# A change to a kernel

A Trainium2 kernel in Tile. Each change is traced through the code before it is run; then its result is given, and at the end why.

## The inputs

From the reference program:

~~~python
D_MODEL = 1024
BATCH = 1
SEQ = 256
DEPTH = 2
MEM_LEN = 256
N_BRANCHES = 4
MIX_WIDTH = D_MODEL // N_BRANCHES
HEAD_DIM = 64
MIX_HEADS = MIX_WIDTH // HEAD_DIM
NSA_CMP_LEN = 32
NSA_CMP_STRIDE = 16
NSA_SLC_LEN = 64
NSA_TOP_N = 8
NSA_WINDOW = 512
Q_BLOCK = 128
FORCE_BONUS = 1e4
N_BUCKETS = 32
MAX_DISTANCE = 128
RET_CHUNK = 128
ROPE_BASE = 10000.0
RET_NORM_EPS = 1e-5
RWKV_DECAY_LORA = 32
RWKV_AAA_LORA = 32
RWKV_GATE_LORA = 64
RWKV_GN_EPS = 64e-5
RWKV_SIZES = (MIX_WIDTH, MIX_WIDTH, MIX_WIDTH, RWKV_DECAY_LORA, RWKV_AAA_LORA, RWKV_GATE_LORA)
RWKV_COLS = sum(RWKV_SIZES)
CONV_WIDTH = 3
XA_HEADS = 4
XA_HEAD_DIM = D_MODEL // XA_HEADS
D_FF = 4 * D_MODEL
IN_SIZES = (MIX_WIDTH, 6 * HEAD_DIM, 3 * MIX_HEADS, 4 * MIX_WIDTH, RWKV_COLS, 3 * MIX_WIDTH, N_BRANCHES * D_MODEL)
IN_COLS = sum(IN_SIZES)
RMS_EPS = 1e-6
NEG_INF = -1e30
DEPTH_2 = 1
D_MIX = D_MODEL
SB_HEAD_DIM = 64
D_SB = D_MIX // 2
SB_HEADS = D_SB // SB_HEAD_DIM
BLOCK_Q = 128
LRU_BLOCKS = 4
def setup_inputs(seed=0):
    out = dict(first_inputs(seed))
    for name, value in second_inputs(seed + 1).items():
        if name != "x":
            out[name + "_2"] = value
    return out
def setup_inputs(seed=0):
    import zlib
    import numpy as np
    out = dict(_drawn_inputs(seed))
    spreads = {}
    factors = {'nsa_cmp_pe': 4.692,
     'ret_norm_g': 5.121,
     'rwkv_w2': 3.081,
     'rwkv_a0': 2.768,
     'rwkv_k_k': 5.525,
     'rwkv_k_a': 4.495,
     'rwkv_ln_g': 5.468,
     'rwkv_ln_b': 5.367,
     'ln_xa_pre': 2.763,
     'ln_xa_post': 2.814,
     'ln_mlp_pre': 2.766,
     'ln_mlp_post': 2.922,
     'q_norm_g_2': 8.0,
     'k_norm_g_2': 6.375,
     'lru_conv_b_2': 6.573,
     'lru_wa_2': 2.692,
     'lru_ba_2': 22.869,
     'lru_bx_2': 8.0,
     'conf_dw_b_2': 5.305,
     'conf_ln_g_2': 4.628,
     'conf_ln_b_2': 64.0,
     'conf_pw_b_2': 6.47,
     'norm2_g_2': 4.125}
    for name, (base, spread) in spreads.items():
        noise = np.random.default_rng([zlib.crc32(name.encode()), seed]).standard_normal(out[name].shape)
        drawn = base * np.exp(spread * noise) if base else spread * noise
        out[name] = jnp.asarray(drawn.astype(out[name].dtype))
    for name, factor in factors.items():
        out[name] = (out[name] * factor).astype(out[name].dtype)
    return out
~~~

## The kernel

This version passes the check below. Parts that the changes do not touch are left out, as marked.

~~~python
import math
from contextlib import ExitStack, contextmanager
import numpy as np
import concourse.bass as bass
import concourse.tile as tile
from concourse import mybir
F32 = mybir.dt.float32
F32R = mybir.dt.float32r
AF = mybir.ActivationFunctionType
ALU = mybir.AluOpType
AX = mybir.AxisListType
PSUM = bass.MemoryType.PSUM
DRAM = bass.MemoryType.DRAM
P = 128
S = 256
D = 1024
KT = D // P
DEPTH = 2
H = 4
# ... lines 20 to 22 left out
OHW = 384
# ... lines 24 to 66 left out
def _constants():
# ... lines 68 to 102 left out
    row, col = t[:, None], a[None, :]
# ... lines 104 to 140 left out
def _pack(inp):
# ... lines 142 to 176 left out
    def fm(w):
        k, c = w.shape
        return w.reshape(k // P, P, c // P, P).transpose(2, 1, 0, 3).reshape(c // P, P, k // P * P)
    w_in = f["w_in"]
    wb, wg, wbr, wa, wa2 = [], [], [], [], []
    for l in range(DEPTH):
# ... lines 183 to 185 left out
        cols = np.concatenate([rk, w[:, 256:384], cv[:, 256:768], cv[:, 0:256], w[:, 652:1164],
                               w[:, 0:256], w[:, 384:448], w[:, 512:576]], axis=1)
        wb.append(fm(cols))
        g = fm(w[:, 3340:]).reshape(4, 8, P, 1024)
        br = np.stack([fm(f["w_branch"][l, m]) for m in range(4)])
        wg.append(g)
        wbr.append(br.reshape(4, 2, 4, P, 256).transpose(0, 1, 3, 2, 4).reshape(4, 2, P, 1024))
        vg = w[:, 1164:1676]
        wa.append(vg.reshape(4, 2, P, 512).transpose(0, 2, 1, 3).reshape(4, P, 1024))
        a2 = np.concatenate([w[:, 448:512], w[:, 576:640], w[:, 640:652]], axis=1)
        wa2.append(a2.reshape(2, 4, P, 140).transpose(0, 2, 1, 3).reshape(2, P, 560))
    out["win_b"] = np.stack(wb)
    out["win_g"] = np.stack(wg)
    out["w_br"] = np.stack(wbr)
    out["win_a"] = np.stack(wa)
    out["win_a2"] = np.stack(wa2)
    out["wq_b"] = np.stack([fm(f["xa_wq"][l]) for l in range(DEPTH)])
    out["wk_b"] = np.stack([fm(f["xa_wkv"][l][:, :D]) for l in range(DEPTH)])
# ... lines 204 to 210 stand in the diff
    out["cmpw"] = cw.reshape(DEPTH, P, 2 * 16 * 64)
    out["pe"] = f["nsa_cmp_pe"].reshape(DEPTH, 16, 2, 64).transpose(0, 2, 3, 1).reshape(DEPTH, P, 16)
    out["lora"] = np.concatenate([f["rwkv_w2"], f["rwkv_a2"], f["rwkv_g2"]], axis=1)
    out["posts"] = np.stack([f["ln_mix_post"], f["ln_xa_post"], f["ln_mlp_post"]], axis=1)
    out["rel_bias"] = f["rel_bias"]
    w2 = f["w_in_2"][0]
    out["w2_b"] = fm(w2[:, 1536:])
    out["w2_a"] = w2[:, :1536]
    bd = np.zeros((2, P, 2, P), np.float32)
    for n, nm in enumerate(("lru_wa_2", "lru_wx_2")):
# ... lines 221 to 225 left out
    out["rows2"] = np.concatenate([f["conf_ln_g_2"], f["conf_ln_b_2"], f["conf_pw_b_2"]], axis=1)[0]
# ... lines 227 to 233 left out
    rt = np.concatenate([f["router_coarse_2"][0], f["router_fine_2"][0]], axis=1)
    out["router"] = rt.reshape(8, P, 36).transpose(1, 0, 2).reshape(P, 288)
    out["eu"] = np.stack([f[nm][0].reshape(32, 4, 2, P, 512) for nm in ("exp_w_gate_2", "exp_w_up_2")], 2).transpose(
# ... lines 237 to 241 left out
class KB:
    def __init__(self, ctx, tc, A, out, dbg=None):
        self.ctx = ctx
        self.scope = 1
        self.tc, self.nc, self.A, self.out = tc, tc.nc, A, out
# ... lines 247 to 252 stand in the diff
        self.rawi = 0
        tp = lambda name, bufs, **k: ctx.enter_context(tc.tile_pool(name=name, bufs=bufs, **k))
        self.cp = tp("cp", 1)
# ... lines 256 to 258 left out
    def nm(self, s):
        self.uid += 1
        return f"{s}_{self.uid}"
# ... lines 262 to 268 left out
    def hT(self):
        return [self.hp.tile([P, 2048], F32R, tag="hT", name=self.nm("hT" + q), bufs=2) for q in "hl"]
    def fm(self, name, dt=F32):
        return self.fp.tile([P, 2048], dt, tag="fm", name=self.nm(name))
# ... lines 273 to 276 left out
    def t(self, name, n, dt=F32, bufs=2):
        if n <= 64:
            return self.tp_.tile([P, n], dt, tag=name, name=self.nm(name), bufs=bufs)
        if name[0] == "o" and name[1].isdigit():
            c = "oo"
        else:
            c = {"r_": "r", "ns": "n", "xa": "n", "gt": "g"}.get(name[:2], "m") + ("1" if n <= 256 else "2" if n <= 518 else "4")
# ... lines 284 to 288 left out
        return self.tp_.tile([P, w], dt, tag=c, name=self.nm(name), bufs=b)[:, :n]
    def ps(self, pool="A", name="ps"):
        if self.scope == 1 and pool == "A":
            pool = "RRRC"[self.acc % 4]
            self.acc += 1
        return self.psp[pool].tile(
            [P, 512], F32, tag="ps" + pool, name=self.nm(name))
    def V(self, name, i=0, n=1):
        o = VEC[name] + i
        return self.vec[:, o:o + n]
# ... lines 299 to 301 left out
    def load_cst(self, k, pool):
        t = pool.tile([P, _nc[k]], F32, tag="cst" + k, name="cst_" + k, bufs=1)
        self.nc.scalar.dma_start(t, self.A["cst_" + k])
        self.cst[k] = t
    def raw(self, src, n):
        if self.scope == 2:
            i = self.rawi
            self.rawi += 1
            if i % 2 == 0:
                self.half = self.wp.tile([P, 2048], F32, tag="raw", name=self.nm("raw"), bufs=NRAW2)
            t = self.half[:, i % 2 * 1024:(i % 2 + 1) * 1024]
            dst = t[:, :n]
            if len(src.shape) == 3:
                dst = dst.rearrange("p (a b) -> p a b", a=src.shape[1])
            self.nc.sync.dma_start(dst, src)
            return t
        i = self.rawi
        self.rawi = (i + 1) % sum(n for _, _, n in self.raws)
        for pool, tag, n_ in self.raws:
            if i < n_:
                break
            i -= n_
        t = pool.tile([P, 1024], F32, tag=tag, name=self.nm("raw"), bufs=n_)
        dst = t[:, :n]
        if len(src.shape) == 3:
            dst = dst.rearrange("p (a b) -> p a b", a=src.shape[1])
        self.nc.sync.dma_start(dst, src)
        return t
    def split(self, raw, n, home=None):
        if home:
            t = self.fm("late", F32R) if home == "f" else self.tp_.tile([P, 2048], F32R, tag="late", name=self.nm("late"),
                                                                        bufs=NLATE)
            hi, lo = t[:, 0:1024], t[:, 1024:]
        else:
            hi = self.hp.tile([P, 1024], F32R, tag="whi", name=self.nm("whi"))
            lo = self.hp.tile([P, 1024], F32R, tag="wlo", name=self.nm("wlo"))
        self.nc.scalar.activation(hi[:, :n], raw[:, :n], AF.Copy)
        self.nc.vector.tensor_tensor(lo[:, :n], raw[:, :n], hi[:, :n].bitcast(F32), op=ALU.subtract)
        return hi, lo
    def weights(self, src, n, home=None):
        return self.split(self.raw(src, n), n, home)
    def mm(self, out, lhsT, rhs, start, stop, **k):
        return self.nc.tensor.matmul(out, lhsT, rhs, start=start, stop=stop, **k)
# ... lines 345 to 353 left out
    def dense_a(self, outs, w, x, k, first, last, tiles=(0, 1)):
        wh, wl = w
        xh, xl = x
        for t in tiles:
            sh = xh[:, k * S + t * P: k * S + t * P + P]
            sl = xl[:, k * S + t * P: k * S + t * P + P]
            for (o, wo, n) in outs[t]:
                self.mm(o, sh, wh[:, wo:wo + n], first, False)
                self.mm(o, sh, wl[:, wo:wo + n], False, False)
            for (o, wo, n) in outs[t]:
                self.mm(o, sl, wh[:, wo:wo + n], False, last)
    def dense_a1024(self, src_k, x, nk, name, homes=(None,) * LATE):
        ps = [[self.ps("A", name) for _ in range(2)] for _ in range(2)]
# ... lines 367 to 379 left out
    def rsqrt(self, out, in_, n, scale, eps):
        self.nc.vector.tensor_scalar(out, in_, scale, eps, op0=ALU.mult, op1=ALU.add)
        self.nc.gpsimd.tensor_tensor(out, out, self.C("nhalf")[:, :n], op=ALU.pow)
    def to_fm(self, xn, gain, name, T=None):
        T = T or self.hT()
# ... lines 385 to 390 left out
        ps = self.ps(pool, name)
        for kk in range(2):
# ... lines 393 to 395 left out
        for kk in range(2):
# ... lines 397 to 403 left out
    def sumsq(self, x, ss, n):
        return self.sumsq_ps(x[:, n * 512:(n + 1) * 512], ss, n)
# ... lines 406 to 413 left out
    def prenorm(self, x, gain, name, sq=None, T=None):
        if sq is None:
            xn = self.fm(name + "n").rearrange("p (t d) -> p t d", t=2)
            xn = [xn[:, t] for t in range(2)]
        else:
            xn = [self.tp_.tile([P, D], F32, tag="xn", name=self.nm("xn"), bufs=2) for _ in range(2)]
        return self.to_fm(self.scaled(x, xn, sq), gain, name, T)
    def scaled(self, x, xn, sq=None):
        nc = self.nc
        xs = []
        for t in range(2):
            dst = xn[t]
            if sq is None:
                ss = self.cp.tile([P, 2], F32, tag="xsq", name=self.nm("xsq"), bufs=4)
                for n in range(2):
                    self.sumsq(x[t], ss, n)
            else:
                ss = sq[t]
# ... lines 432 to 441 left out
    def postnorm(self, ps, row, x):
        nc = self.nc
        sq = [self.cp.tile([P, 2], F32, tag="xsq", name=self.nm("xsq"), bufs=4) for _ in range(2)]
        self.last = None
        for t in range(2):
            ss = self.cp.tile([P, 2], F32, tag="po_ss", name=self.nm("po_ss"), bufs=4)
            g = []
            for n in range(2):
                i1 = self.sumsq_ps(ps[t][n], ss, n)
                gn = self.hp.tile([P, 512], F32, tag="pj", name=self.nm("pj"), bufs=2)
                i2 = nc.vector.tensor_tensor(gn, ps[t][n], row[:, n * 512:(n + 1) * 512], op=ALU.mult)
                g.append(gn)
            if t:
                self.last = i1.ins, i2.ins
                with self.behind():
                    self.sumsq(x[0], sq[0], 1)
            r = self.rstd(ss)
            for n in range(2):
                xv = x[t][:, n * 512:(n + 1) * 512]
                nc.vector.scalar_tensor_tensor(xv, g[n], r, xv, op0=ALU.mult, op1=ALU.add)
                if n == 0 or t:
                    self.sumsq(x[t], sq[t], n)
        return sq
    def post_a(self, ps, row):
        ss = self.cp.tile([P, 2], F32, tag="po_ss", name=self.nm("po_ss"), bufs=4)
        g = []
        for n in range(2):
            self.sumsq_ps(ps[n], ss, n)
            gn = self.hp.tile([P, 512], F32, tag="pj", name=self.nm("pj"), bufs=2)
            self.nc.vector.tensor_tensor(gn, ps[n], row[:, n * 512:(n + 1) * 512], op=ALU.mult)
            g.append(gn)
        return ss, g
    def post_b(self, x, ss, g):
        sq = self.cp.tile([P, 2], F32, tag="xsq", name=self.nm("xsq"), bufs=4)
        r = self.rstd(ss)
        for n in range(2):
            xv = x[:, n * 512:(n + 1) * 512]
            self.nc.vector.scalar_tensor_tensor(xv, g[n], r, xv, op0=ALU.mult, op1=ALU.add)
            self.sumsq(x, sq, n)
# ... lines 481 to 490 stand in the diff
        ps = self.ps("C", "xT")
        for k in range(4):
            m = self.nc.tensor.transpose(ps[:, k * P:(k + 1) * P], xn[:, n * 512 + k * P:n * 512 + (k + 1) * P],
# ... lines 494 to 499 left out
        self.last = i1.ins, i2.ins
    def turnover(self, ps, row, x, gain, ws):
        T = self.hT()
        z = [self.ps("B", "first") for _ in range(2)]
        def unit(t, qs):
            for q in qs:
                for kk in range(2):
                    k = 2 * q + kk
                    (wh, wl), (sh, sl) = ws[q], (y[:, k * S + t * P:k * S + t * P + P] for y in T)
                    wc = slice(kk * 512, (kk + 1) * 512)
# ... lines 510 to 522 stand in the diff
        unit(1, range(4))
        return T, z
    @contextmanager
    def behind(self, on=True):
        if on:
            with self.tc.issue_after(self.last[0]), self.tc.issue_after(self.last[1]):
                yield
        else:
            yield
    def row(self, src, name):
        t = self.tp_.tile([P, D], F32, tag=name, name=self.nm(name))
        self.nc.sync.dma_start(t, src.unsqueeze(0).to_broadcast([P, D]))
        return t
    def bcast_row(self, src, n, name, bufs=1):
        t = self.t(name, n, bufs=bufs)
        self.nc.sync.dma_start(t, src.unsqueeze(0).to_broadcast([P, n]))
        return t
    def psum_scope(self, st, **pools):
        for k, n in pools.items():
            self.psp[k] = st.enter_context(self.tc.tile_pool(name="ps" + k, bufs=n, space=PSUM))
    def setup(self):
# ... lines 544 to 554 stand in the diff
        self.c8 = self.cp.tile([P, 2], F32, tag="c8", name="c8")
        tmp = self.t("lamt", 2)
        lam = self.V("lru_lam", 0, 2)
        nc.scalar.activation(tmp, lam, AF.Abs)
# ... lines 559 to 568 left out
        nc.vector.tensor_copy(hm(rbx)[:32], rb[:32, :].unsqueeze(2).to_broadcast([32, 4, P]))
# ... lines 570 to 574 left out
        scr = self.dp.tile([H, P, OHW], F32, tag="bscr", name="bscr")
        for h in range(H):
            ps = self.ps("C", "bias")
            self.mm(ps[:, :OHW], hm(rbh)[:33, h, :], ohr[:33, :], True, False)
            self.mm(ps[:, :OHW], hm(rbl)[:33, h, :], ohr[:33, :], False, True)
# ... lines 580 to 588 stand in the diff
    def head_stats(self, src, n, eps, name):
        nc = self.nc
        mu = self.t(name + "hs_mu", 8, bufs=2)
        nc.vector.tensor_reduce(mu, src, axis=AX.X, op=ALU.add)
# ... lines 593 to 595 left out
        nc.vector.tensor_tensor(d3, src, mu.unsqueeze(2).to_broadcast([P, 8, 64]), op=ALU.subtract)
        sq = self.t(name + "hs_sq", 512, bufs=1)
        nc.scalar.activation(sq, d, AF.Square)
        var = self.t(name + "hs_v", 8, bufs=2)
        nc.vector.tensor_reduce(var, sq.rearrange("p (g e) -> p g e", g=8), axis=AX.X, op=ALU.add)
        self.rsqrt(var, var, 8, 1.0 / 64, eps)
        nc.vector.tensor_tensor(d3, d3, var.unsqueeze(2).to_broadcast([P, 8, 64]), op=ALU.mult)
# ... lines 603 to 608 left out
        nc.vector.tensor_tensor(lo, ps, hi.bitcast(F32), op=ALU.subtract)
        return hi, lo
    def to_o(self, y, name):
        ps = self.ps("C", name)
# ... lines 613 to 617 left out
    def b_tiles(self, l, hT, idx, pool="B"):
        ps = None
        for n, i in enumerate(idx):
            with self.behind(idx[0] == 6 and 0 < n < 4):
                w = self.weights(self.A["win_b"][l, i], 1024)
# ... lines 623 to 626 left out
            yield i, v
    def rwkv_in(self, l, hT):
        nc = self.nc
        Z = self.fm("rz")
# ... lines 631 to 635 left out
    def rwkv(self, l):
        nc, A = self.nc, self.A
        tt, stt, ts = nc.vector.tensor_tensor, nc.vector.scalar_tensor_tensor, nc.vector.tensor_scalar
        act = nc.scalar.activation
        Z3 = self.rw_z
        Dt = self.fm("rd")
        M = Dt[:, :7 * S].rearrange("p (j s) -> p j s", j=7)
        order = (6, 2, 3, 0, 1, 4, 5)
        for j in order:
            tt(M[:, j], Z3[:, j, 0:S], Z3[:, j, 1:], op=ALU.subtract)
            stt(M[:, j], M[:, j], self.V(f"mu{l}", j), Z3[:, j, 1:], op0=ALU.mult, op1=ALU.add)
        r, k, v, lo = M[:, 0:2], M[:, 2:4], M[:, 4:6], M[:, 6]
        lw = self.t("r_loraw", 256)
        nc.sync.dma_start(lw, A["lora"][l])
        LT = self.t("r_lorat", 256)
        act(LT[0:32], lo[0:32], AF.Tanh)
# ... lines 652 to 659 stand in the diff
            js = slice(j * S, (j + 1) * S)
            self.mm(pw[:, js], lw[0:32, j * P:(j + 1) * P], LT[0:32], True, True)
            act(sw[:, js], pw[:, js], AF.Tanh, scale=0.5, bias=hb[:, j:j + 1])
            self.mm(pa[:, js], lw[32:64, j * P:(j + 1) * P], lo[32:64], True, True)
            act(a[:, js], pa[:, js], AF.Tanh, scale=0.5, bias=hb[:, 2 + j:3 + j])
        ts(sw, sw, -0.5 * EXPM, -0.5 * EXPM, op0=ALU.mult, op1=ALU.add)
        ts(a, a, 0.5, 0.5, op0=ALU.mult, op1=ALU.add)
        c = self.t("r_cc", 512)
        for j in range(2):
            js = slice(j * S, (j + 1) * S)
# ... lines 670 to 675 left out
        kk, sq = self.t("r_kk", 512), self.t("r_sq", 512)
        for j in range(2):
            js = slice(j * S, (j + 1) * S)
            act(kk[:, js], k[:, j], AF.Copy, scale=self.V(f"k_k{l}", j))
        act(sq, kk, AF.Square)
        pn = self.ps("R", "pn")
# ... lines 682 to 686 left out
        ts(rn, pn[:, 0:8], 1e-24, None, op0=ALU.max)
# ... lines 688 to 690 left out
        pr = self.ps("R", "pr")
# ... lines 692 to 695 left out
        tt(kk, kk, pr, op=ALU.mult)
# ... lines 697 to 711 left out
        tt(Bt, kk, a, op=ALU.mult)
# ... lines 713 to 719 left out
        pb = self.ps("R", "pb")
# ... lines 721 to 728 left out
            ps = self.ps("R", "tm" + name)
# ... lines 730 to 748 left out
            ps = self.ps("R", nm)
# ... lines 750 to 758 left out
        for i in range(2):
# ... lines 760 to 762 left out
            pgs = [self.ps("R", "g") for _ in range(2)]
# ... lines 764 to 787 left out
            N, X = self.t("r_n", 256), self.t("r_x", 256)
# ... lines 789 to 828 left out
                ps = self.ps("R", "tat")
# ... lines 830 to 835 left out
        pg = self.ps("R", "pg")
# ... lines 837 to 840 left out
        g8 = lambda x: x.rearrange("p (g e) -> p g e", g=8)
# ... lines 842 to 851 left out
                pu = [self.ps("R", "pu")[:, :256].rearrange("p (w j s) -> p w j s", w=2, j=2) for _ in range(2)]
# ... lines 853 to 864 left out
                pS = self.ps("R", "pS")
# ... lines 866 to 880 left out
        py = self.ps("R", "py")
# ... lines 882 to 890 left out
        tt(ys, ys, py, op=ALU.add)
# ... lines 892 to 896 left out
        ps = self.to_o(yn, "o2")
# ... lines 898 to 907 left out
    def conv(self, l, hT):
# ... lines 909 to 913 left out
        Y = self.t("cv_y", 512)
# ... lines 915 to 933 left out
    def a_proj(self, l, hT, ps=None):
        nc = self.nc
        if ps is None:
            ps = [self.ps("C", "vg") for _ in range(2)]
            for q in range(4):
                w = self.weights(self.A["win_a"][l, q], 1024)
                for kk in range(2):
                    k = 2 * q + kk
                    self.dense_a([[(ps[t], kk * 512, 512)] for t in range(2)], w, hT, k, k == 0, k == 7)
        vr, gr = self.t("rt_v", 512), self.t("rt_g", 512)
        for t in range(2):
            nc.scalar.activation(vr[:, t * S:(t + 1) * S], ps[t][:, :S], AF.Copy)
            nc.vector.tensor_copy(gr[:, t * S:(t + 1) * S], ps[t][:, S:])
        return vr, gr
    def a_small(self, l, hT):
        nc = self.nc
        ps = self.ps("B", "va2")
        ws = [self.weights(self.A["win_a2"][l, q], 560) for q in range(2)]
# ... lines 952 to 965 left out
    def retention(self, l, hT, vr, gr):
        nc = self.nc
        tt = nc.vector.tensor_tensor
        R = self.t("rt_r", 1024)
        for i, v in self.b_tiles(l, hT, range(14, 18)):
# ... lines 971 to 974 left out
            if n % 2:
# ... lines 976 to 978 left out
                ws = slice((n - 1) * S, (n + 1) * S)
# ... lines 980 to 1008 left out
        nc.scalar.activation(sg, gr, AF.Tanh, scale=0.5)
        nc.vector.scalar_tensor_tensor(sg, sg, 1.0, gr, op0=ALU.add, op1=ALU.mult)
        nc.vector.scalar_tensor_tensor(yn, yn, 0.5, sg, op0=ALU.mult, op1=ALU.mult)
        self.dump(f"ret{l}", yn)
        ps = self.to_o(yn, "o1")
# ... lines 1014 to 1021 left out
    def nsa_in(self, l, hT):
        nc, A = self.nc, self.A
        tt, ts = nc.vector.tensor_tensor, nc.vector.tensor_scalar
# ... lines 1025 to 1030 left out
        kk = self.t("ns_kk", 512)
# ... lines 1032 to 1049 left out
    def nsa(self, l, z, vsw):
        nc, A = self.nc, self.A
        tt, ts = nc.vector.tensor_tensor, nc.vector.tensor_scalar
        act = nc.scalar.activation
        cw, pe, kc, vc, kk, q = z
# ... lines 1055 to 1059 left out
        X = self.t("ns_xx", 512)
# ... lines 1061 to 1085 left out
        ts(gt, gt, 0.5, 0.5, op0=ALU.mult, op1=ALU.add)
        po = self.ps("C", "nso")
        o4 = po.rearrange("p (j t) -> p j t", j=2)
        for i in range(2):
# ... lines 1090 to 1097 left out
            st = boff + 31
# ... lines 1099 to 1171 left out
    def merge(self, l, m, hT, o, merged, first, pools="B"):
        nc = self.nc
        for dt in range(8):
            if dt % 4 == 0:
                wbr = self.weights(self.A["w_br"][l, m, dt // 4], 1024)
            w = self.weights(self.A["win_g"][l, m, dt], 1024)
# ... lines 1178 to 1180 left out
            T = self.t("gt_T", 256, bufs=3)
            nc.scalar.activation(T, ps[:, 0:S], AF.Tanh, scale=0.5)
            md = merged[:, dt * S:(dt + 1) * S]
            if first:
# ... lines 1185 to 1188 left out
    def split_fm(self, src, name, scale=1.0, nt=8):
        nc = self.nc
        hi, lo = self.fm(name + "h", F32R), self.fm(name + "l", F32R)
        for k in range(nt):
            s = slice(k * S, (k + 1) * S)
            nc.scalar.activation(hi[:, s], src[:, s], AF.Copy, scale=scale)
            nc.vector.scalar_tensor_tensor(lo[:, s], src[:, s], scale, hi[:, s].bitcast(F32),
# ... lines 1196 to 1218 stand in the diff
        self.merge(l, 1, hT, o1, merged, False, "BR")
        o2 = self.rwkv_out(l, *y2)
        self.merge(l, 2, hT, o2, merged, False, "BR")
# ... lines 1222 to 1224 left out
    def mix_out(self, l, mT):
        row = self.bcast_row(self.A["posts"][l, 0], D, "post", bufs=2)
        ps = self.dense_a1024(lambda k: self.A["w_mix_out"][l, k * P:(k + 1) * P, :], mT, KT, "mo")
        self.xsq = self.postnorm(ps, row, self.x)
        self.dump_x(f"xmix{l}")
    def mem(self):
        mem = self.fm("mem")
# ... lines 1232 to 1234 left out
    def kv(self, l, mT):
        nc, A = self.nc, self.A
        K = self.fm("K")
        for f in range(8):
            w = self.weights(A["wk_b"][l, f], 1024)
# ... lines 1240 to 1242 left out
        ps = self.dense_a1024(lambda k: A["wv_a"][l, k * P:(k + 1) * P, :], mT, KT, "vproj")
        V = self.fm("V")
        for t in range(2):
            for n in range(2):
                nc.scalar.activation(V[:, t * D + n * 512:t * D + (n + 1) * 512], ps[t][n], AF.Copy)
        return K, V
    def xo(self):
        return [self.tp_.tile([P, 2048], F32R, tag="xo", name=self.nm("xo" + q), bufs=4) for q in "hl"]
    def xattn(self, l, K, V):
        nc, A = self.nc, self.A
        act = nc.scalar.activation
        hT = self.prenorm(self.x, f"ln_xa_pre{l}", "xh", self.xsq, self.xo())
# ... lines 1255 to 1284 left out
        def values(h, pT):
# ... lines 1286 to 1309 left out
        row, gain = self.row(A["posts"][l, 1], "post"), self.row(A["pres"][2 * l], "gain")
        ps = self.dense_a1024(lambda k: A["xa_wo"][l, k * P:(k + 1) * P, :], (oh, ol), KT, "wo", "fffft")
        ws = [self.weights(A["w1_a"][l, q], 1024) for q in range(4)]
        return self.turnover(ps, row, self.x, gain, ws)
    def mlp(self, l, hT, z):
        nc, A = self.nc, self.A
        act = nc.scalar.activation
        stt = nc.vector.scalar_tensor_tensor
        row = self.row(A["posts"][l, 2], "post")
        gain = self.row(A["pres"][1 + 2 * l], "gain")
        acc = [[self.ps("A", "w2") for _ in range(2)] for _ in range(2)]
        h4 = self.fm("h4", F32R)
        h4h, h4l = (h4[:, n * 1024:(n + 1) * 1024].rearrange("p (f t s) -> p f t s", f=4, t=2) for n in range(2))
        def first(ps):
# ... lines 1324 to 1334 left out
        def up(f):
# ... lines 1336 to 1345 left out
            self.hidden = i1.ins, i2.ins
# ... lines 1347 to 1350 left out
        def down(f, h):
            n = f - 32 + len(homes)
            w = self.weights(A["mlp_w2"][l, f * P:(f + 1) * P, :], 1024, homes[n] if n >= 0 else None)
            if n < 0:
                self.dense_a(outs, w, h, 0, f == 0, False)
            else:
                late.append((f, w, h))
        s0, s1 = first(z[0]), first(z[1])
# ... lines 1359 to 1367 left out
        for t in range(2):
            for f, w, h in late:
                self.dense_a(outs, w, h, 0, False, f == 31, (t,))
        with self.tc.issue_after(self.hidden[0]), self.tc.issue_after(self.hidden[1]):
            ws = [self.sb_weights(0, q) if l else self.weights(A["win_a"][1, q], 1024) for q in range(4)]
        return self.turnover(acc, row, self.x, gain, ws)
# ... lines 1374 to 1380 stand in the diff
        ss = self.t("sb_ss", 16)
        g8 = lambda x: x.rearrange("p (g e) -> p g e", g=8)
# ... lines 1383 to 1393 stand in the diff
            nc.vector.tensor_scalar(gain, self.V("q_norm"), 0.125, None, op0=ALU.mult)
        T = self.t("qkT", 1024)
        for jp in range(2):
            ps = self.ps("C", "sbT")
            for jj in range(2):
                for t in range(2):
                    o = (2 * g + t) * 512 + (2 * jp + jj) * P
# ... lines 1401 to 1426 stand in the diff
            qh, kh = qT[bb, j * S:(j + 1) * S], kT[bb, j * S:(j + 1) * S]
            pz = self.ps("C", "sbz")
            self.mm(pz[:, 0:S], kh[:, 0:P], qh, True, True)
            self.mm(pz[:, S:S + P], kh[:, P:S], qh[:, P:S], True, True)
            zz = pz[:, 0:384]
            e, lk, z = self.t("sb_e", 384), self.t("sb_lk", 384), self.t("sb_z", 384)
            act(e, zz, AF.Abs)
            act(e, e, AF.Exp, scale=-1.0)
            act(e, e, AF.Ln, bias=1.0)
            stt(lk, zz, 0.0, e, op0=ALU.max, op1=ALU.add)
            tt(lk, lk, self.C("mneg"), op=ALU.mult)
            stt(z, zz, 0.0, e, op0=ALU.min, op1=ALU.subtract)
            z3 = z.rearrange("p (g s) -> p g s", g=3)
            nc.gpsimd.tensor_tensor(z3[:, 0:3:2], z3[:, 0:3:2], self.C("amask").unsqueeze(1).to_broadcast([P, 2, P]),
                                    op=ALU.add)
            px = self.ps("A", "sbx")
            self.warm(px[:, 384:512])
            self.mm(px[:, 0:S], self.C("sufx"), lk[:, 0:S], True, False)
            self.mm(px[:, P:S], self.C("ones"), lk[:, S:S + P], False, True)
# ... lines 1446 to 1456 stand in the diff
        for n, i in enumerate(idx):
            with self.behind(idx[0] == 4 and n in (1, 2, 3)):
                w = self.weights(self.A["w2_b"][i], 1024)
# ... lines 1460 to 1463 left out
            step()
            yield i, v
# ... lines 1466 to 1468 left out
    def lru_in(self, hT, step):
        act = self.nc.scalar.activation
        X = self.t("lr_x", 518)
        x3 = X.rearrange("p (j s) -> p j s", j=2)
        self.nc.gpsimd.memset(x3[:, :, 0:3], 0.0)
        G = self.t("lr_g", 512)
        for i, v in self.w2_tiles(hT, range(0, 4), step):
# ... lines 1476 to 1480 left out
    def lru(self, x3, G, ynorm):
        nc, A = self.nc, self.A
        tt, stt, ts = nc.vector.tensor_tensor, nc.vector.scalar_tensor_tensor, nc.vector.tensor_scalar
# ... lines 1484 to 1486 left out
        ts(Q, Q, 0.044715, 1.0, op0=ALU.mult, op1=ALU.add)
# ... lines 1488 to 1493 left out
        hb = self.t("lr_hb", 4)
# ... lines 1495 to 1497 left out
        R, I = self.t("lr_r", 512), self.t("lr_i", 512)
# ... lines 1499 to 1511 left out
        T = self.t("lr_t", 512)
# ... lines 1513 to 1525 left out
        ps = self.ps("B", "lrT")
# ... lines 1527 to 1535 left out
        nc, A = self.nc, self.A
# ... lines 1537 to 1542 left out
        for i, v in self.w2_tiles(hT, range(4, 8), pool="A"):
# ... lines 1544 to 1556 left out
        ps = self.ps("B", "dw")
# ... lines 1558 to 1571 left out
    def conf_tail(self, Y, ynorm):
        nc, A = self.nc, self.A
        tt, stt, ts = nc.vector.tensor_tensor, nc.vector.scalar_tensor_tensor, nc.vector.tensor_scalar
# ... lines 1575 to 1579 left out
        ps = self.ps("B", "cfT")
# ... lines 1581 to 1584 left out
        st = self.t("cf_st", 4)
# ... lines 1586 to 1591 left out
        sq = self.t("cf_q", 512)
# ... lines 1593 to 1600 left out
        act(sq, d, AF.Exp, scale=-1.0)
        act(sq, sq, AF.Ln, bias=1.0)
        act(sq, sq, AF.Exp, scale=-1.0)
        tt(d, d, sq, op=ALU.mult)
        yield
        ps = self.ps("B", "cfU")
# ... lines 1607 to 1612 left out
        ps = self.ps("B", "cfp")
# ... lines 1614 to 1619 left out
        yield
        for t in range(2):
            ynorm(t, y[:, t * S:(t + 1) * S], 768, 256)
    def dense2_in(self, hT, first):
        nc, A = self.nc, self.A
        act = nc.scalar.activation
        qkn, yn = self.fm("qkn"), self.fm("yn")
        xs = [yn[:, 0:D], yn[:, D:]]
        def ynorm(t, src, o, w):
            ss = self.t("y_ss", 1, bufs=6)
            act(xs[t][:, o:o + w], src, AF.Square, scale=float(w) ** -0.5, accum_out=ss)
            self.rsqrt(ss, ss, 1, 1.0, 1e-6)
            nc.vector.tensor_scalar(xs[t][:, o:o + w], src, ss, None, op0=ALU.mult)
        u3 = self.conformer_in(hT)
        q = self.sb_heads(0, first, qkn)
        Y = self.t("cf_y", 512)
        conv = self.conf_conv(u3, Y)
        nc.sync.dma_start(self.router, A["router"])
        x3, G = self.lru_in(hT, lambda: next(conv, None))
        lru = self.lru(x3, G, ynorm)
# ... lines 1640 to 1651 stand in the diff
            pre = nc.scalar.preload_act_table_set("natural_log_exp_and_others")
        wo = lambda k: self.weights(A["w_out"][k * P:(k + 1) * P, :], 1024)
        held = []
        def side():
            tail = self.conf_tail(Y, ynorm)
            for n in range(8):
                next(tail, None)
                if n in EARLY:
# ... lines 1660 to 1666 stand in the diff
        po = [[self.ps("B", "wout") for _ in range(2)], None]
        outs = lambda: [[(po[t][n], n * 512, 512) for n in range(2)] if po[t] else None for t in range(2)]
        for k in (4, 5, 6, 7):
            if k - 4 >= len(held):
                held.append((k, wo(k)))
            self.dense_a(outs(), held[k - 4][1], yT, k, k == 4, False, (0,))
        for t in range(2):
            ynorm(t, ya[t], 0, 512)
        for kp in (0, 1):
            self.to_fm_part(yT, xs, "out_norm", "yT", kp, "C")
        po[1] = [self.ps("A", "wout") for _ in range(2)]
        for k, w in held:
            self.dense_a(outs(), w, yT, k, k == 4, False, (1,))
        held = [(k, wo(k)) for k in (0, 1, 2, 3)]
        r3 = self.router.rearrange("p (k c) -> p k c", k=KT)
        nc.vector.tensor_tensor(r3, r3, self.V("norm2", 0, KT).unsqueeze(2).to_broadcast([P, KT, 36]), op=ALU.mult)
        keep = self.tc.keep_in_program_order
        hT2 = [self.t("hT2", 1024) for _ in range(2)]
        self.xsq = [self.cp.tile([P, 2], F32, tag="xsq", name=self.nm("xsq"), bufs=4) for _ in range(2)]
        self.L = self.cp.tile([P, 72], F32, tag="r_L", name="r_L", bufs=1)
        self.xh, self.xl = self.fm("xh", F32R), self.fm("xl", F32R)
        self.rs = [None, None]
        pl = []
        def out_half(t, n, ks):
            for k in ks:
                w = held[k][1]
# ... lines 1693 to 1707 left out
                pl.append(self.ps("A", "logits"))
# ... lines 1709 to 1752 left out
        nc.vector.tensor_reduce(m, v, axis=AX.X, op=ALU.min)
        nc.vector.tensor_tensor(out, v, m.unsqueeze(2).to_broadcast([P, 2, n]), op=ALU.is_equal)
    def m(self, name, n, dt=F32, bufs=1):
        return self.tp_.tile([P, n], dt, tag="m_" + name, name=self.nm(name), bufs=bufs)
    def route(self):
        nc, A = self.nc, self.A
        tt, ts = nc.vector.tensor_tensor, nc.vector.tensor_scalar
# ... lines 1760 to 1771 left out
        nc.vector.tensor_reduce(mx, lc, axis=AX.X, op=ALU.max)
# ... lines 1773 to 1781 left out
        nc.vector.tensor_reduce(m1, sl, axis=AX.X, op=ALU.max)
# ... lines 1783 to 1786 left out
        nc.vector.tensor_reduce(m2, sl, axis=AX.X, op=ALU.max)
# ... lines 1788 to 1840 left out
        t = pool.tile([P, 2048], F32, tag=tag, name=self.nm("raw"), bufs=n)
# ... lines 1842 to 1859 left out
    def experts(self, x=None):
        nc, A = self.nc, self.A
        tt, stt = nc.vector.tensor_tensor, nc.vector.scalar_tensor_tensor
        act = nc.scalar.activation
        y = [[self.ps("A", "y") for _ in range(2)] for _ in range(2)]
# ... lines 1865 to 1917 left out
        def gated(ps):
            T = self.m("GU", 512)
# ... lines 1920 to 1956 left out
        for p in range(17):
            last = p == 16
            if not last:
                if p % 2 == 0:
                    X = nX
# ... lines 1962 to 1967 left out
            if not last:
# ... lines 1969 to 1974 left out
                T = gated(ps)
# ... lines 1976 to 2006 left out
    def layer(self, l, pool, pre):
# ... lines 2008 to 2011 left out
        with ExitStack() as st:
            self.tp_ = pool(st, f"xat{l}")
            K, V = self.kv(l, memT)
# ... lines 2015 to 2018 left out
    def run(self):
        tc = self.tc
        dense = ExitStack()
        self.hp = dense.enter_context(tc.tile_pool(name="hp", bufs=4))
        with ExitStack() as st:
# ... lines 2024 to 2029 left out
            pool = lambda st, name: st.enter_context(tc.tile_pool(name=name, bufs=1, reuse_waits="tile"))
# ... lines 2031 to 2034 left out
    def second(self, dense, pre, moe=True):
        tc = self.tc
        with ExitStack() as st:
            pool = lambda name, bufs=1, s=st, **k: s.enter_context(
                tc.tile_pool(name=name, bufs=bufs, reuse_waits="tile", **k))
# ... lines 2040 to 2077 left out
~~~

## The check

Each version is built for the chip and then run in the instruction-level simulator with its race detector on. The run must end, and the outputs must be finite and agree with the reference within bounds. A version can fail by a data race, a semaphore race, a deadlock, NaN or inf, wrong values, a read of memory that it has not written, or a refusal by the build. The simulator fills memory that was never written with NaN and refuses most reads of bytes that still belong to an earlier tile. Tile gives a tile its slot at its first write; tiles of one tag take their slots in the order in which the code first writes them, while other ready work may be reordered; a deadlock over slots is found when the kernel is built. The race detector takes semaphore waits and drains, with what follows from them, as order. Queue order serves between TensorE's matmuls and transposes, except in the row-tile case below; on another engine it does not order a compute instruction's write after an earlier compute instruction's read, whatever the distance. It also counts as data races, when nothing orders them, two engines on one PSUM bank and 32-partition quadrant, reads included; two matmuls from different row tiles of one tiling mode into one bank and quadrant; and two Pool instructions in which different Q7 cores both read or both write the same 16 partitions, the cores being counted from each operand's start partition. A wait on an engine's compute instruction covers its earlier compute instructions. Most reads of SBUF or PSUM bytes last written under another tensor's name are refused, padding included.

## Change 1, to the kernel above

~~~diff
--- before.py
+++ after.py
@@ -204,7 +204,7 @@
     out["wv_a"] = f["xa_wkv"][:, :, D:]
     out["w1_b"] = np.stack([fm(f["mlp_w1"][l][:, 512:]) for l in range(DEPTH)])
     out["w1_a"] = f["mlp_w1"][:, :, :512].reshape(DEPTH, 4, 2, P, 512).transpose(0, 1, 3, 2, 4).reshape(DEPTH, 4, P, 1024)
-    out["pres"] = np.stack([f["ln_mlp_pre"][0], f["ln_mix_pre"][1], f["ln_mlp_pre"][1], f["norm1_g_2"][0]])
+    out["pres"] = np.stack([f["ln_mlp_pre"][0], f["ln_mix_pre"][1], f["ln_mlp_pre"][1], f["norm1_g_2"][0], f["ln_mix_pre"][0]])
     for n in ("w_mix_out", "xa_wo", "mlp_w2"):
         out[n] = f[n]
     cw = f["nsa_cmp_w"].reshape(DEPTH, 2, 16, 2, 64, 64).transpose(0, 3, 4, 2, 1, 5)
@@ -247,6 +247,7 @@
         self.dbg = dbg or {}
         self.uid = 0
         self.xsq = self.last = None
+        self.fresh = False
         self.acc = 0
         self.moe_ = 0
         self.cst = {}
@@ -481,10 +482,15 @@
         return sq
     def pre_a(self, x, sq, gain):
         r = self.rstd(sq)
-        xn = self.tp_.tile([P, D], F32, tag="xn", name=self.nm("xn"), bufs=2)
+        if self.fresh:
+            xn = self.fm("xn")
+        else:
+            xn = self.tp_.tile([P, D], F32, tag="xn", name=self.nm("xn"), bufs=2)
         for n in range(2):
             ns = slice(n * 512, (n + 1) * 512)
-            self.nc.vector.scalar_tensor_tensor(xn[:, ns], x[:, ns], r, gain[:, ns], op0=ALU.mult, op1=ALU.mult)
+            m = self.nc.vector.scalar_tensor_tensor(xn[:, ns], x[:, ns], r, gain[n] if self.fresh else gain[:, ns],
+                                                    op0=ALU.mult, op1=ALU.mult)
+        self.normed = m.ins
         return xn
     def pre_b(self, xn, T, t, n, keep):
         hi, lo = (y.rearrange("p (k t s) -> p k t s", k=KT, t=2)[:, 4 * n:4 * n + 4, t] for y in T)
@@ -510,13 +516,23 @@
                     for a, b in ((sh, wh), (sh, wl), (sl, wh)):
                         m = self.mm(z[t], a, b[:, wc], a is sh and b is wh and k == 0, a is sl and k == KT - 1)
                         self.tc.keep_in_program_order(m)
-        a0 = self.post_a(ps[0], row)
-        xn = self.pre_a(x[0], self.post_b(x[0], *a0), gain)
-        a1 = self.post_a(ps[1], row)
+        def tile(t, a):
+            if a:
+                return self.pre_a(x[t], self.post_b(x[t], *a), gain)
+            sq = self.cp.tile([P, 2], F32, tag="xsq", name=self.nm("xsq"), bufs=4)
+            for n in range(2):
+                self.sumsq(x[t], sq, n)
+            return self.pre_a(x[t], sq, gain)
+        a0 = ps and self.post_a(ps[0], row)
+        xn = tile(0, a0)
+        if self.fresh:
+            with self.tc.issue_after(self.normed):
+                ws = ws()
+        a1 = ps and self.post_a(ps[1], row)
         for n in range(2):
             self.pre_b(xn, T, 0, n, n)
         unit(0, (0, 1, 2))
-        xn = self.pre_a(x[1], self.post_b(x[1], *a1), gain)
+        xn = tile(1, a1)
         self.pre_b(xn, T, 1, 0, True)
         unit(0, (3,))
         self.pre_b(xn, T, 1, 1, True)
@@ -544,11 +560,21 @@
         nc, A = self.nc, self.A
         x = self.xp.tile([P, 2 * D], F32, tag="x", name="x")
         self.x = [x[:, t * D:(t + 1) * D] for t in range(2)]
-        for t in range(2):
-            nc.sync.dma_start(self.x[t], A["x"][t * P:(t + 1) * P, :])
+        grow = self.hp.tile([P, D], F32, tag="whi", name="grow")
+        self.load_cst("a", self.cp)
+        nc.scalar.dma_start(grow[0:1, :], A["pres"][4].unsqueeze(0))
         self.vec = self.cp.tile([P, NV], F32, tag="vec", name="vec")
         nc.scalar.dma_start(self.vec, A["vec"])
-        self.load_cst("a", self.cp)
+        nc.sync.dma_start(self.x[0], A["x"][0:P, :])
+        self.raw0 = self.raw(A["win_a"][0, 0], 1024)
+        nc.sync.dma_start(self.x[1], A["x"][P:S, :])
+        one = self.hp.tile([P, 1024], F32, tag="wlo", name="one")[:, 0:512]
+        nc.vector.memset(one, 1.0)
+        self.gain0 = [self.ps("R", "gain") for _ in range(2)]
+        for _ in range(2):
+            self.mm(self.gain0[1], one[:, 0:P], one, True, True)
+        for n in range(2):
+            self.mm(self.gain0[n], one[0:1, 0:P], grow[0:1, n * 512:(n + 1) * 512], True, True)
     def setup_late(self):
         nc, A = self.nc, self.A
         self.load_cst("b", self.kp)
@@ -580,9 +606,12 @@
             bs = self.t("bsb", OHW, bufs=2)
             nc.vector.tensor_copy(bs, ps[:, :OHW])
             nc.scalar.dma_start(scr[h], bs)
+        self.scr = scr
+    def load_bias(self):
+        nc = self.nc
         self.bias = self.kp.tile([P, H, S], F32, tag="bias", name="bias")
         for h in range(H):
-            fl = scr[h].rearrange("p j -> (p j)")
+            fl = self.scr[h].rearrange("p j -> (p j)")
             skew = bass.AP(tensor=fl.tensor, offset=fl.offset + 127, ap=[[OHW - 1, P], [1, S]])
             nc.scalar.dma_start(self.bias[:, h, :], skew)
         self.dump("bias", self.bias)
@@ -652,8 +681,9 @@
         act(LT[64:128], lo[64:128], AF.Tanh, scale=0.5)
         ts(LT[64:128], LT[64:128], 0.5, 0.5, op0=ALU.mult, op1=ALU.add)
         hb = self.t("hb", 4)
-        ts(hb[:, 0:2], self.V(f"w0{l}", 0, 2), 0.5, None, op0=ALU.mult)
-        ts(hb[:, 2:4], self.V(f"a0{l}", 0, 2), 0.5, None, op0=ALU.mult)
+        with self.behind():
+            ts(hb[:, 0:2], self.V(f"w0{l}", 0, 2), 0.5, None, op0=ALU.mult)
+            ts(hb[:, 2:4], self.V(f"a0{l}", 0, 2), 0.5, None, op0=ALU.mult)
         pw, pa = self.ps("R", "pw"), self.ps("R", "pa")
         sw, a = self.t("r_c", 512), self.t("r_a", 512)
         for j in range(2):
@@ -1196,23 +1226,25 @@
                                            op0=ALU.mult, op1=ALU.subtract)
         return hi, lo
     def mix(self, l, hT=None, first=None):
-        if first is None:
-            hT = self.prenorm(self.x, f"ln_mix_pre{l}", "h", self.xsq)
-        else:
-            vr, gr = self.a_proj(l, hT, first)
+        if l == 0:
+            self.fresh = True
+            ws = lambda: [self.split(self.raw0, 1024)] + [self.weights(self.A["win_a"][0, q], 1024) for q in (1, 2, 3)]
+            hT, first = self.turnover(None, None, self.x, self.gain0, ws)
+            self.fresh = False
+        vr, gr = self.a_proj(l, hT, first)
         self.rwkv_in(l, hT)
         if l == 0:
             with self.behind():
                 self.setup_late()
         z = self.nsa_in(l, hT)
         vsw = self.a_small(l, hT)
+        if l == 0:
+            self.load_bias()
         y2 = self.rwkv(l)
         o0 = self.nsa(l, z, vsw)
         o3 = self.conv(l, hT)
         merged = self.fm("merged")
         self.merge(l, 3, hT, o3, merged, True)
-        if first is None:
-            vr, gr = self.a_proj(l, hT)
         o1 = self.retention(l, hT, vr, gr)
         mem = self.mem()
         self.merge(l, 0, hT, o0, merged, False)
@@ -1374,7 +1406,7 @@
     def sb_weights(self, g, c):
         src = self.A["w2_a"][2 * c * P:(2 * c + 2) * P, g * 512:(g + 1) * 512].rearrange("(k p) c -> p k c", p=P)
         return self.weights(src, 1024)
-    def sb_heads(self, g, ps, qkn):
+    def sb_heads(self, g, ps, qkn, between=lambda: None):
         nc = self.nc
         tt = nc.vector.tensor_tensor
         act = nc.scalar.activation
@@ -1383,11 +1415,13 @@
         for t in range(2):
             sq = self.t("sb_sq", 512)
             act(sq, ps[t], AF.Square)
-            nc.vector.tensor_reduce(ss[:, 8 * t:8 * t + 8], g8(sq), axis=AX.X, op=ALU.add)
-        self.rsqrt(ss, ss, 16, 1.0 / 64, 1e-6)
+            st = ss[:, 8 * t:8 * t + 8]
+            nc.vector.tensor_reduce(st, g8(sq), axis=AX.X, op=ALU.add)
+            self.rsqrt(st, st, 8, 1.0 / 64, 1e-6)
         for t in range(2):
             dst = qkn[:, (2 * g + t) * 512:(2 * g + t + 1) * 512]
             tt(g8(dst), g8(ps[t]), ss[:, 8 * t:8 * t + 8].unsqueeze(2).to_broadcast([P, 8, 64]), op=ALU.mult)
+        between()
         gain = self.V("k_norm")
         if g == 0:
             gain = self.t("qg", 1)
@@ -1401,26 +1435,44 @@
                     nc.tensor.transpose(ps[:, jj * S + t * P:jj * S + t * P + P], qkn[:, o:o + P], self.C("ident"))
             act(T[:, jp * 512:(jp + 1) * 512], ps, AF.Copy, scale=gain)
         return T
-    def sb_kv(self, hT, step, qkn):
+    def sb_chunk(self, w, c, hT, ps):
+        for kk in range(2):
+            k = 2 * c + kk
+            self.dense_a([[(ps[t], kk * 512, 512)] for t in range(2)], w, hT, k, k == 0, k == 7)
+    def sb_keys(self, hT, step, qkn):
+        ps = [self.ps("A", "qkv") for _ in range(2)]
+        ws = [self.sb_weights(1, c) for c in range(4)]
+        for t in range(2):
+            for c in range(4):
+                for kk in range(2):
+                    self.dense_a([[(p, kk * 512, 512)] for p in ps], ws[c], hT, 2 * c + kk, c + kk == 0, c + kk == 4, (t,))
+                step()
+                if c % 2:
+                    step()
+        ws = [self.sb_weights(2, 0)]
         V2 = self.t("v2", 1024)
-        for g in (1, 2):
-            ps = [self.ps("A", "qkv") for _ in range(2)]
-            for c in range(4):
-                w = self.sb_weights(g, c)
-                for kk in range(2):
-                    k = 2 * c + kk
-                    self.dense_a([[(ps[t], kk * 512, 512)] for t in range(2)], w, hT, k, k == 0, k == 7)
-                    step()
-            if g == 1:
-                kT = self.sb_heads(1, ps, qkn)
-        for t in range(2):
-            self.nc.scalar.activation(V2[:, t * 512:(t + 1) * 512], ps[t], AF.Copy)
-        return kT, V2
-    def sb_attention(self, qT, kT, V2, side):
+        values = self.sb_values(hT, V2, ws)
+        return self.sb_heads(1, ps, qkn, lambda: next(values)), V2, values
+    def sb_values(self, hT, V2, ws):
+        ps = [self.ps("A", "qkv") for _ in range(2)]
+        for c in range(4):
+            self.sb_chunk(ws[c] if c < 1 else self.sb_weights(2, c), c, hT, ps)
+            if c == 3:
+                for t in range(2):
+                    self.nc.scalar.activation(V2[:, t * 512:(t + 1) * 512], ps[t], AF.Copy)
+            yield
+    def sb_attention(self, qT, kT, side):
         nc = self.nc
         tt, stt = nc.vector.tensor_tensor, nc.vector.scalar_tensor_tensor
         act = nc.scalar.activation
-        yb = [self.ps("A", "sby") for _ in range(2)]
+        kT, V2, values = kT
+        yb, held = None, []
+        def summed(h, z):
+            vs = slice(h * 64, h * 64 + 64)
+            v1 = slice(512 + h * 64, 512 + h * 64 + 64)
+            self.mm(yb[0][:, vs], z[:, 0:P], V2[:, vs], True, True)
+            self.mm(yb[1][:, vs], z[:, P:S], V2[:, vs], True, False)
+            self.mm(yb[1][:, vs], z[:, S:S + P], V2[:, v1], False, True)
         for h in range(8):
             j, b = divmod(h, 2)
             bb = slice(64 * b, 64 * b + 64)
@@ -1446,11 +1498,14 @@
             self.mm(px[:, S:S + P], self.C("sufx"), lk[:, S:S + P], True, True)
             tt(z, z, px[:, 0:384], op=ALU.add)
             act(z, z, AF.Exp)
-            vs = slice(h * 64, h * 64 + 64)
-            v1 = slice(512 + h * 64, 512 + h * 64 + 64)
-            self.mm(yb[0][:, vs], z[:, 0:P], V2[:, vs], True, True)
-            self.mm(yb[1][:, vs], z[:, P:S], V2[:, vs], True, False)
-            self.mm(yb[1][:, vs], z[:, S:S + P], V2[:, v1], False, True)
+            held.append((h, z))
+            next(values, None)
+            if h > 1:
+                if yb is None:
+                    yb = [self.ps("A", "sby") for _ in range(2)]
+                for q in held:
+                    summed(*q)
+                held = []
             next(side, None)
         return yb
     def w2_tiles(self, hT, idx, step=lambda: None, pool="B"):
@@ -1640,12 +1695,12 @@
         def step():
             next(lru, None)
             next(conv, None)
-        k, v = self.sb_kv(hT, step, qkn)
+        k = self.sb_keys(hT, step, qkn)
         for g in (lru, conv):
             for _ in g:
                 pass
-        return q, k, v, Y, xs, ynorm
-    def dense2_out(self, q, k, v, Y, xs, ynorm):
+        return q, k, Y, xs, ynorm
+    def dense2_out(self, q, k, Y, xs, ynorm):
         nc, A = self.nc, self.A
         act = nc.scalar.activation
         with self.tc.issue_after(self.last_tanh.ins):
@@ -1660,7 +1715,7 @@
                     held.append((4 + len(held), wo(4 + len(held))))
                 yield
         with self.tc.issue_after(pre.ins):
-            ya = self.sb_attention(q, k, v, side())
+            ya = self.sb_attention(q, k, side())
         yT = self.hT()
         for kp in (2, 3):
             self.to_fm_part(yT, xs, "out_norm", "yT", kp, "B")
~~~

### Trace

1. Diff in order.
- `pres` gains a fifth row; `self.fresh` is added.
- `pre_a`: with `fresh`, xn comes from tag `fm` and gain is two PSUM tiles; `self.normed` is recorded.
- `turnover`: optional `ps`, helper `tile`, lazy `ws`.
- `setup`: `grow` (whi), `one` (wlo), `raw0`, two R banks `gain0`, reordered DMAs.
- `load_bias` is split off and called after `a_small`.
- `hb` writes are put under `behind()`.
- `mix`: layer 0 enters through `turnover`, and `a_proj` always receives `first`.
- `sb_heads`: rsqrt per 8 columns, and a `between` hook.
- `sb_kv` becomes `sb_keys` plus generator `sb_values`; attention holds z for heads 0 to 2. The return of `dense2_in` and the signature of `dense2_out` shrink.

2. Gain row. `A["pres"][4].unsqueeze(0)` is [1,1024] and goes to `grow[0:1, :]`. The matmul reads `grow[0:1, n*512:(n+1)*512]` and `one[0:1, 0:P]`: K=1, M=128, N=512, one bank each. Unwritten partitions 1 to 127 of `grow` are not read. `one` is memset over 512 columns, and both uses stay inside them. Result: gain times 1.0 on every partition.

3. Are the two warm matmuls into `gain0[1]` a hazard? They use K=128, start True; the K=1 matmul follows with start True and replaces all 512 columns on all partitions. All begin at row 0. The 128-row and 32-row cases are not two row tiles of one mode, so queue order between TensorE instructions serves. Nothing reads between.

4. Operands of the fresh `scalar_tensor_tensor`: x in SBUF, r a pointer scalar, `gain[n]` in PSUM. The Trainium skill's PSUM page permits one PSUM tensor input on VectorE; the second would read as zeros, and here there is only one. The output is SBUF float32. xn is 2048 wide with columns 0 to 1023 written; `pre_b` reads `n*512 + k*P` up to 1023. No padding is touched.

5. `turnover` with `ps=None`: `a0` is None, so `tile(0, None)` fills `sq[:,0]` and `sq[:,1]` through `sumsq`, as `post_b` does. With `ps` a list, `tile` calls `post_b` then `pre_a`, the old sequence. `row` is used only in `post_a`.

6. `ws = ws()` rebinds the local that `unit` closes over; `unit(0, ...)` runs afterwards, so it sees a list. The splits go behind `self.normed`, the second xn multiply of tile 0. That instruction needs x, r and gain, none of which depend on a weight. No circle forms. In non-fresh calls `ws` is already a list.

7. whi slots (hp bufs=4): grow, then q = 0 to 3, five tiles. `grow` is released after the second K=1 matmul, which needs no weight, so q=3 can take its slot. wlo behaves likewise with `one`. `raw0` is raw index 0; the others follow in index order. Whether `self.raws` and `self.psp["R"]` exist when `setup` runs is in omitted lines.

8. Values in layer 0: `unit` accumulates k = 0 to 7 against win_a[0,q], the format used for win_a[1,q]. start holds only for sh·wh at k=0, stop for sl·wh at k=7. z[0], z[1] are separate banks. `a_proj` then reads columns 0:256 and 256:512 of each, as in layer 1. Gain is ln_mix_pre[0], applied once, in xn. `vr` and `gr` are live through `setup_late`; the counts for tag m2 are omitted. `setup_late`'s temporaries do not wait on readers of vr, so they free themselves.

9. `self.last` for `behind()`: `pre_b` ends with `self.last = i1.ins, i2.ins`, so it is set before `setup_late` and `hb`. The edges point to earlier instructions. `load_bias` reads `self.scr[h]` with the same skewed pattern after all four DRAM writes, and its bias tile is written in `mix` before `nsa`, which comes later.

10. `sb_heads`: `st` is 8 columns at 8t; reduce, rsqrt in place and the broadcast use the same slice. Divisor and epsilon are unchanged.

11. `sb_keys` flags: c+kk==0 only at (0,0). c+kk==4 only at (3,1), since c ≤ 3. Middle (1,1) gives 2: neither. Each t has its own bank. The four weights fill the four whi slots until t=1 ends; `sb_weights(2, 0)` waits for the first release, which needs only key matmuls. There are 12 step calls instead of 16, and the `for g in (lru, conv)` loops drain the rest.

12. Generator count: `between` runs c=0; h=0 runs c=1; h=1 runs c=2; h=2 runs c=3 and writes both halves of V2. The first `summed` comes afterwards in h=2 (`h > 1`). V2 is written before being read. hT stays live until c=3; `yT = self.hT()` is first written after attention.

13. PSUM pool A: value sums hold 2, px needs 1, and yb starts only after the V2 copies are issued. The old code needed yb 2 plus px 1, so at least 3 exist. With 3: px2 uses the third; its reader is z2; values c=3 frees two; yb takes them. No cycle. Whether pool A closes between `dense2_in` and `dense2_out` is in omitted lines.

14. New burst at h=2: mm for yb[1] of head 1 has start True and needs only V2's first half, while head 0's accumulating mm needs the second half. Could the former be issued between head 0's start and accumulate, clearing its bits over the bank? The Trainium skill's PSUM page says such a clear would make the accumulation overwrite. Both write yb[1], one bank of one tensor; same-bank TensorE pairs keep queue order under the bank-level tracking, so head 0's pair ends first. This is the narrowest point.

15. z lifetimes: z0, z1 live while e2, lk2, z2 are made, so five `sb_` tiles. The slot count of their tag is omitted.

16. `with issue_after(pre.ins)` now covers values' ScalarE splits and V2 copies. `pre` is issued behind `last_tanh`, issued in `dense2_in`; that activation needs none of values c=1 to 3. No circle.

17. Weighing: no certain fault was found. The riskiest new access is the accumulation into `yb[1][:, vs]` in the burst, closed by bank order on one tensor and complete triples in `summed`. Residual risks are m2 slot counts and pool availability in `setup`. The forecast is a pass.

Verdict before the run: it passes the check (chance of passing: 74 in 100).

### Result

The version passed the check. It also gave the right result on a Trainium2 chip.

## Why change 1 passed

A near version read memory that it had not written, or went out of bounds:

~~~text
RuntimeError: Attempt to read data for sbuf tensor v2_2253_13540 (id: 1794) accessed memory that's potentially conflicting with
  - late_2143_12790 (line 273, 
~~~

From that version to this one:

~~~diff
--- before.py
+++ after.py
@@ -1501,5 +1501,5 @@
             held.append((h, z))
             next(values, None)
-            if h:
+            if h > 1:
                 if yb is None:
                     yb = [self.ps("A", "sby") for _ in range(2)]
~~~

The tightest place is the first read of `V2` in `summed`. `sb_values` writes both halves of `V2` only in its fourth trip, under `if c == 3:`. `between()` takes the c=0 trip. `next(values, None)` in `sb_attention` then takes c=1 at h=0, c=2 at h=1 and c=3 at h=2. `if h > 1:` stands after that call, so the burst for heads 0, 1 and 2 is traced after both `AF.Copy` writes, and Tile has real writes to order the matmuls behind. By then `V2` also has its slot, taken at the first of those writes.

The near version's `if h:` lets the burst run at h=1, after c=2 only. `self.mm(yb[0][:, vs], z[:, 0:P], V2[:, vs], True, True)` then reads a tile with no write before it in the program. Its message names `v2` as the tensor read and `late` as the tensor whose bytes conflict, which is this case. The rule comes from the check: a tile gets its slot at its first write, and most reads of bytes that still belong to an earlier tile are refused. The edit between the two versions changes that condition alone.

The trace in hindsight. The forecast was right, and step 12 decided it with the correct trip count, ending at "V2 is written before being read". It checked this as an ordinary item; step 17 ranked the `yb[1]` accumulation as riskiest instead. Step 11 is false in "The four weights fill the four whi slots until t=1 ends": the last reader of `ws[0]` is the c=0 trip of t=1, so its slot frees there. The no-cycle conclusion stands. Step 6 is too wide in "The splits go behind `self.normed`": `issue_after` holds only instructions on that instruction's engine, so the VectorE subtracts wait and the ScalarE `AF.Copy` halves do not; its conclusion also stands. Steps 7, 8, 13, 15 and 16 rested partly on left-out lines: the pools present in `setup`, the `m2` count, pool A's span, the slot count of the `sb_` tiles' tag and where `last_tanh` is set. The pass settles those for the build and the simulator, and the right result on a chip agrees.

To carry over. When the writes of a tile move into the last trip of a generator, count every `next` call, those made through a hook included, up to the first reader, and confirm that the reader's guard lies after the writing trip.
